# A change to a kernel

A Trainium2 kernel in Tile. Each change is traced through the code before it is run; then its result is given, and at the end why.

## The reference

~~~python
import jax, jax.numpy as jnp
from jax import lax
import numpy as np
D_MODEL = 1024
BATCH = 1
SEQ = 2048
DEPTH = 1
CONV_WIDTH = D_MODEL
CONV_KERNEL = 31
HEAD_DIM = 64
N_Q_HEADS = 16
N_KV_HEADS = 4
GROUP = N_Q_HEADS // N_KV_HEADS
ATTN_WIDTH = N_Q_HEADS * HEAD_DIM
KV_WIDTH = N_KV_HEADS * HEAD_DIM
WINDOW = 128
BLOCK = 128
ROPE_THETA = 10000.0
RMS_EPS = 1e-5
LN_EPS = 1e-5
N_BRANCHES = 2
SECTION_WIDTHS = (
    2 * CONV_WIDTH,
    CONV_WIDTH,
    ATTN_WIDTH,
    KV_WIDTH,
    KV_WIDTH,
    ATTN_WIDTH,
    N_BRANCHES * D_MODEL,
)
SPLIT_POINTS = tuple(int(v) for v in np.cumsum(SECTION_WIDTHS)[:-1])
IN_WIDTH = sum(SECTION_WIDTHS)
kernel_name = "hybrid_conformer_conv_swa_sink_gated_block"
def rmsnorm(x, g):
    xf = x.astype(jnp.float32)
    y = xf * lax.rsqrt(jnp.mean(xf * xf, axis=-1, keepdims=True) + RMS_EPS)
    return (y * g.astype(jnp.float32)).astype(x.dtype)
def layernorm(x, g, b):
    xf = x.astype(jnp.float32)
    mu = jnp.mean(xf, axis=-1, keepdims=True)
    var = jnp.mean(jnp.square(xf - mu), axis=-1, keepdims=True)
    y = (xf - mu) * lax.rsqrt(var + LN_EPS)
    return (y * g.astype(jnp.float32) + b.astype(jnp.float32)).astype(x.dtype)
def rope(t, pos):
    inv_freq = ROPE_THETA ** (-jnp.arange(0, HEAD_DIM, 2, dtype=jnp.float32) / HEAD_DIM)
    ang = pos.astype(jnp.float32)[:, None] * inv_freq[None, :]
    cos = jnp.cos(ang)[None, :, None, :]
    sin = jnp.sin(ang)[None, :, None, :]
    tf = t.astype(jnp.float32)
    t1, t2 = jnp.split(tf, 2, axis=-1)
    out = jnp.concatenate([t1 * cos - t2 * sin, t2 * cos + t1 * sin], axis=-1)
    return out.astype(t.dtype)
def conformer_conv(glu_in, w_dw, b_dw, ln_g, ln_b):
    a, b = jnp.split(glu_in, 2, axis=-1)
    h = a * jax.nn.sigmoid(b)
    h = lax.conv_general_dilated(
        h, w_dw[:, None, :].astype(h.dtype), window_strides=(1,),
        padding=[(CONV_KERNEL - 1, 0)],
        dimension_numbers=("NWC", "WIO", "NWC"),
        feature_group_count=CONV_WIDTH) + b_dw
    h = layernorm(h, ln_g, ln_b)
    return jax.nn.silu(h)
def sliding_window_attention(q, k, v, sinks):
    B, S = q.shape[0], q.shape[1]
    nb = S // BLOCK
    qb = q.reshape(B, nb, BLOCK, N_KV_HEADS, GROUP, HEAD_DIM)
    def band(t):
        tb = t.reshape(B, nb, BLOCK, N_KV_HEADS, HEAD_DIM)
        prev = jnp.pad(tb, ((0, 0), (1, 0), (0, 0), (0, 0), (0, 0)))[:, :-1]
        return jnp.concatenate([prev, tb], axis=2)
    kb, vb = band(k), band(v)
    scores = jnp.einsum("bnqhgd,bnkhd->bnhgqk", qb, kb).astype(jnp.float32) * (HEAD_DIM ** -0.5)
    qi = jnp.arange(BLOCK)[:, None]
    kj = jnp.arange(2 * BLOCK)[None, :]
    rel = qi + BLOCK - kj
    in_window = (rel >= 0) & (rel < WINDOW)
    key_pos = jnp.arange(nb)[:, None, None] * BLOCK - BLOCK + kj[None]
    mask = in_window[None] & (key_pos >= 0)
    scores = jnp.where(mask[None, :, None, None], scores, jnp.float32(-1e30))
    sink = sinks.astype(jnp.float32).reshape(N_KV_HEADS, GROUP)[None, None, :, :, None, None]
    m = jnp.maximum(jnp.max(scores, axis=-1, keepdims=True), sink)
    p = jnp.exp(scores - m)
    denom = jnp.sum(p, axis=-1, keepdims=True) + jnp.exp(sink - m)
    probs = (p / denom).astype(v.dtype)
    out = jnp.einsum("bnhgqk,bnkhd->bnqhgd", probs, vb)
    return out.reshape(B, S, ATTN_WIDTH)
def setup_inputs(seed: int = 0) -> dict:
    key = jax.random.key(seed)
    ks = jax.random.split(key, 13)
    f32 = jnp.float32
    x = jax.random.normal(ks[0], (BATCH, SEQ, D_MODEL), f32)
    norm_g = 1.0 + 0.02 * jax.random.normal(ks[1], (DEPTH, D_MODEL), f32)
    w_in = jax.random.normal(ks[2], (DEPTH, D_MODEL, IN_WIDTH), f32) * D_MODEL ** -0.5
    conv_dw_w = jax.random.normal(ks[3], (DEPTH, CONV_KERNEL, CONV_WIDTH), f32) * CONV_KERNEL ** -0.5
    conv_dw_b = 0.02 * jax.random.normal(ks[4], (DEPTH, CONV_WIDTH), f32)
    conv_ln_g = 1.0 + 0.02 * jax.random.normal(ks[5], (DEPTH, CONV_WIDTH), f32)
    conv_ln_b = 0.02 * jax.random.normal(ks[6], (DEPTH, CONV_WIDTH), f32)
    w_conv_out = jax.random.normal(ks[7], (DEPTH, CONV_WIDTH, D_MODEL), f32) * CONV_WIDTH ** -0.5
    attn_sinks = 0.5 * jax.random.normal(ks[8], (DEPTH, N_Q_HEADS), f32)
    w_attn_out = jax.random.normal(ks[9], (DEPTH, ATTN_WIDTH, D_MODEL), f32) * ATTN_WIDTH ** -0.5
    w_out = jax.random.normal(ks[10], (DEPTH, D_MODEL, D_MODEL), f32) * D_MODEL ** -0.5
    final_norm_g = 1.0 + 0.02 * jax.random.normal(ks[11], (D_MODEL,), f32)
    return {"x": x, "norm_g": norm_g, "w_in": w_in, "conv_dw_w": conv_dw_w,
            "conv_dw_b": conv_dw_b, "conv_ln_g": conv_ln_g, "conv_ln_b": conv_ln_b,
            "w_conv_out": w_conv_out, "attn_sinks": attn_sinks, "w_attn_out": w_attn_out,
            "w_out": w_out, "final_norm_g": final_norm_g}
def reference(x, norm_g, w_in, conv_dw_w, conv_dw_b, conv_ln_g, conv_ln_b,
              w_conv_out, attn_sinks, w_attn_out, w_out, final_norm_g):
    B, S = x.shape[0], x.shape[1]
    pos = jnp.arange(S, dtype=jnp.int32)
    for l in range(DEPTH):
        h = rmsnorm(x, norm_g[l])
        proj = jnp.einsum("bsd,de->bse", h, w_in[l])
        glu_in, conv_gate, q, k, v, attn_gate, merge_logits = jnp.split(proj, SPLIT_POINTS, axis=-1)
        c = conformer_conv(glu_in, conv_dw_w[l], conv_dw_b[l], conv_ln_g[l], conv_ln_b[l])
        y_conv = jnp.einsum("bsc,cd->bsd", c * jax.nn.silu(conv_gate), w_conv_out[l])
        q = rope(q.reshape(B, S, N_Q_HEADS, HEAD_DIM), pos)
        k = rope(k.reshape(B, S, N_KV_HEADS, HEAD_DIM), pos)
        v = v.reshape(B, S, N_KV_HEADS, HEAD_DIM)
        a = sliding_window_attention(q, k, v, attn_sinks[l])
        y_attn = jnp.einsum("bsa,ad->bsd", a * jax.nn.silu(attn_gate), w_attn_out[l])
        gates = jax.nn.sigmoid(merge_logits)
        g_conv, g_attn = jnp.split(gates, 2, axis=-1)
        merged = g_conv * y_conv + g_attn * y_attn
        x = x + jnp.einsum("bsd,de->bse", merged, w_out[l])
    return rmsnorm(x, final_norm_g)
_drawn_inputs = setup_inputs
def setup_inputs(seed=0):
    import zlib
    import numpy as np
    out = dict(_drawn_inputs(seed))
    spreads = {}
    factors = {'norm_g': 8.0,
     'conv_dw_b': 25.215,
     'conv_ln_g': 108.55,
     'conv_ln_b': 106.38,
     'attn_sinks': 200.0,
     'final_norm_g': 22.616}
    for name, (base, spread) in spreads.items():
        noise = np.random.default_rng([zlib.crc32(name.encode()), seed]).standard_normal(out[name].shape)
        drawn = base * np.exp(spread * noise) if base else spread * noise
        out[name] = __import__('jax').numpy.asarray(drawn.astype(out[name].dtype))
    for name, factor in factors.items():
        out[name] = (out[name] * factor).astype(out[name].dtype)
    return out
~~~

## The kernel

This version passes the check below.

~~~python
from collections import deque
from contextlib import ExitStack
from itertools import cycle
import numpy as np
import concourse.bass as bass
import concourse.tile as tile
from concourse import mybir
from concourse._compat import with_exitstack
from concourse.masks import make_identity
F32 = mybir.dt.float32
F32R = mybir.dt.float32r
I32 = mybir.dt.int32
AF = mybir.ActivationFunctionType
ALU = mybir.AluOpType
AX = mybir.AxisListType
P = 128
S = 2048
D = 1024
KC = D // P
T = 1024
NSWEEP = S // T
NB = T // P
TH = 512
TAPS = 31
HALO = TAPS - 1
HD = 64
NH = 16
NKV = 4
GQ = NH // NKV
C_GLU_A, C_GLU_B, C_CGATE, C_Q, C_K, C_V, C_AGATE, C_MC, C_MA = (
    0, 1024, 2048, 3072, 4096, 4352, 4608, 5632, 6656)
HH = HD // 2
E_Q, E_K = 3072 // P, 4096 // P
NR = TAPS + 4
EPS = 1e-5
NEG = -1e30
MM_US = 0.2275
LN_LAT = (9.0, 15.0)
LN_EVERY = 2.4
GLU_AFTER = (0, 4, 8, 12, 16, 20, 24, 28)
CONV_EVERY = 2.0
ATT_EVERY = 13.4
LAT = (16.0, 12.0)
SCALE = HD ** -0.5
@with_exitstack
def hybrid_block(ctx: ExitStack, tc: tile.TileContext, x, par_d, w_in, w_conv, sinks, w_attn, w_out,
                 fin_g, rope_t, out):
    nc = tc.nc
    pe, act, dve, pool = nc.tensor, nc.scalar, nc.vector, nc.gpsimd
    const = ctx.enter_context(tc.tile_pool(name="const", bufs=1))
    slots = ctx.enter_context(tc.tile_pool(name="slots", bufs=1))
    stage = ctx.enter_context(tc.tile_pool(name="stage", bufs=4))
    work = ctx.enter_context(tc.tile_pool(name="work", bufs=2))
    mm_ps = ctx.enter_context(tc.tile_pool(name="mm_ps", bufs=3, space=bass.MemoryType.PSUM))
    tp_ps = ctx.enter_context(tc.tile_pool(name="tp_ps", bufs=3, space=bass.MemoryType.PSUM))
    sc_ps = ctx.enter_context(tc.tile_pool(name="sc_ps", bufs=1, space=bass.MemoryType.PSUM))
    dram = ctx.enter_context(tc.tile_pool(name="dram", bufs=1, space=bass.MemoryType.DRAM))
    x2, out2 = x[0], out[0]
    wout = w_out[0].rearrange("(k p) e -> p k e", p=P)
    def f(ap):
        return ap.bitcast(F32)
    H = [f"h{i}" for i in range(16)]
    A = [f"a{i}" for i in range(16)]
    C = [f"c{i}" for i in range(8)]
    WIDE = set(C) | {"a14", "a15", "h14", "h15"}
    def slot(tag, shape, dt, name):
        n = int(np.prod(shape[1:]))
        full = HALO + T + 2 if tag in WIDE else 1024
        t = slots.tile([P, full], dt, tag=tag, name=name)
        v = t[:, 0:n]
        if len(shape) == 3:
            v = v.rearrange("p (a b) -> p a b", b=shape[2])
        elif len(shape) == 4:
            v = v.rearrange("p (a b c) -> p a b c", b=shape[2], c=shape[3])
        return v
    def t2k(name, dt=F32):
        return work.tile([P, TH], dt, tag="t2k", name=name, bufs=5)
    rot = {}
    def next_of(key, tags):
        rot.setdefault(key, cycle(range(len(tags))))
        return tags[next(rot[key])]
    def load_first(half):
        xs = []
        for j in range(4):
            r0 = (4 * half + j) * P
            xs.append(slot(A[7 * half + j], [P, D], F32, f"xf{half}_{j}"))
            nc.sync.dma_start(out=xs[-1], in_=x2[r0:r0 + P, :])
        return xs
    x_first = load_first(0)
    ident_r = const.tile([P, P], F32R, name="ident_r")
    ident = f(ident_r)
    ident_0 = slot(A[4], [P, P], F32, "ident_0")
    make_identity(nc, ident_0)
    dve.tensor_copy(out=ident_r, in_=ident_0)
    ones_0 = slot(A[5], [P, P], F32, "ones_0")
    dve.memset(ones_0, 1.0 / D)
    ones = const.tile([P, P], F32R, name="ones")
    dve.tensor_copy(out=ones, in_=ones_0)
    causal = const.tile([P, P], F32, name="causal")
    dve.memset(causal, 1.0)
    pool.affine_select(out=causal, in_=causal, pattern=[[-1, P]], compare_op=ALU.is_ge, fill=0.0,
                       base=0, channel_multiplier=1)
    causal_i = causal.bitcast(I32).unsqueeze(1).broadcast_to([P, GQ, P])
    eps = const.tile([P, 2], F32, name="eps_t")
    dve.memset(eps, EPS)
    act.activation(out=eps[:, 1:2], in_=eps[:, 0:1], func=AF.Sqrt)
    eps = eps[:, 0:1]
    sink_bc = const.tile([P, NH], F32, name="sink_bc")
    nsink = const.tile([P, NH], F32, name="nsink")
    nc.sync.dma_start(out=sink_bc, in_=sinks.partition_broadcast(P).rearrange("p o h -> p (o h)"))
    dve.tensor_scalar(out=nsink, in0=sink_bc, scalar1=-1.0, scalar2=None, op0=ALU.mult)
    par = const.tile([P, KC, NR], F32, name="par")
    nc.sync.dma_start(out=par, in_=par_d)
    def tap(c, j):
        return par[:, c, j:j + 1]
    g_norm = par[:, :, TAPS:TAPS + 1]
    def cbias(c):
        return par[:, c, TAPS + 1:TAPS + 2]
    def lng(c):
        return par[:, c, TAPS + 2:TAPS + 3]
    def lnb(c):
        return par[:, c, TAPS + 3:TAPS + 4]
    glu_halo = const.tile([P, KC, HALO], F32, name="glu_halo")
    dve.memset(glu_halo, 0.0)
    spill = {n: dram.tile([NSWEEP * KC, P, T], F32, name=f"d_{n}")
             for n in ("att", "ag", "cg", "ma", "mc")}
    d_q = dram.tile([2, 2, P, S // P, GQ, P], F32, name="d_q")
    d_k = dram.tile([2, 2, P, S], F32, name="d_k")
    v_halo = const.tile([P, NKV, 2, HD], F32R, name="v_halo")
    class Line:
        t = 0.0
        late = []
        bg = deque()
        soon = deque()
        bg_t = 0.0
        every = 2.0
        def spend(self, us):
            self.t += us
            if self.soon:
                self.soon.popleft()()
            while True:
                if self.bg and self.bg_t <= self.t:
                    self.bg.popleft()()
                    self.bg_t += self.every
                    continue
                if not self.bg:
                    self.bg_t = max(self.bg_t, self.t)
                due = sorted((c for c in self.late if c[0] <= self.t), key=lambda c: c[0])
                for c in due:
                    if c[2]():
                        self.late.remove(c)
                        self.step(c[1], c[2])
                        break
                else:
                    return
        def step(self, chain, ok):
            got = next(chain, None)
            if got is not None:
                self.t += got[0]
                self.late.append((self.t + got[1], chain, ok))
        def start(self, chain, ok=lambda: True):
            self.step(chain, ok)
        def after(self, us, chain):
            self.late.append((self.t + us, chain, lambda: True))
        def finish_bg(self):
            while self.bg:
                self.bg.popleft()()
        def finish(self):
            self.finish_bg()
            while self.late:
                self.t = max(self.t, min(c[0] for c in self.late))
                self.spend(0.1)
        def run(self, items):
            held = None
            for item in items:
                item[0]()
                if held is not None:
                    for us in held[1]():
                        self.spend(us)
                held = item
            for us in held[1]():
                self.spend(us)
            self.finish()
    line = Line()
    def split_lo(out_, full, hi, eng):
        eng.tensor_tensor(out=out_, in0=full, in1=f(hi), op=ALU.subtract)
    def load_w(src, name):
        parts = []
        for kh in range(2):
            raw = stage.tile([P, 4, P], F32, tag="raw", name=f"raw_{name}{kh}")
            nc.sync.dma_start(out=raw, in_=src[:, 4 * kh:4 * kh + 4, :])
            hi = stage.tile([P, 4, P], F32R, tag="whi", name=f"whi_{name}{kh}")
            lo = stage.tile([P, 4, P], F32R, tag="wlo", name=f"wlo_{name}{kh}")
            act.copy(hi, raw)
            split_lo(lo, raw, hi, pool)
            parts.append((hi, lo))
        return lambda k: (parts[k // 4][0][:, k % 4, :], parts[k // 4][1][:, k % 4, :])
    def project(src, rhs, name, evac, halves=(0, 1)):
        got = {}
        def prefetch():
            got["w"] = load_w(src, name)
        def blocks():
            for half in halves:
                ps = mm_ps.tile([P, TH], F32, tag="mm", name=f"mm_{name}{half}")
                for k in range(KC):
                    whi, wlo = got["w"](k)
                    r = rhs(k, half)
                    for i, (a, b) in enumerate(((whi, r[:, 0, :]), (whi, r[:, 1, :]), (wlo, r[:, 0, :]))):
                        pe.matmul(out=ps, lhsT=a, rhs=b, start=(k == 0 and i == 0),
                                  stop=(k == KC - 1 and i == 2))
                    if k == KC - 1:
                        evac(half, ps)
                    yield 3 * MM_US
        def by_halves():
            return [project(src, rhs, f"{name}{h}", evac, (h,)) for h in range(2)]
        return prefetch, blocks, by_halves
    def put_split(dst, src32, lo_eng):
        act.copy(dst[:, 0, :], src32)
        split_lo(dst[:, 1, :], src32, dst[:, 0, :], lo_eng)
    def make_tiles(tags, half, name):
        return [slot(tags[half * 8 + k], [P, 2, TH], F32R, f"{name}{half}_{k}") for k in range(KC)]
    raw_tags = cycle(("raw", "whi", "wlo"))
    def raw_tile(name):
        return stage.tile([P, TH], F32, tag=next(raw_tags), name=name)
    def build_h(s, b, tiles):
        r0 = s * T + b * P
        xt, ss = [], work.tile([P, 2], F32, tag="ss", name=f"ss{s}_{b}")
        for i in range(2):
            xh = raw_tile(f"x{s}_{b}_{i}")
            nc.sync.dma_start(out=xh, in_=x2[r0:r0 + P, i * TH:(i + 1) * TH])
            act.activation(out=t2k(f"sq{s}_{b}_{i}"), in_=xh, func=AF.Square,
                           accum_out=ss[:, i:i + 1])
            xt.append(xh)
        rs = work.tile([P, 2], F32, tag="rs", name=f"rs{s}_{b}")
        dve.tensor_tensor(out=rs[:, 0:1], in0=ss[:, 0:1], in1=ss[:, 1:2], op=ALU.add)
        act.activation(out=rs[:, 1:2], in_=rs[:, 0:1], func=AF.Sqrt, bias=eps, scale=1.0 / D)
        dve.reciprocal(out=rs[:, 0:1], in_=rs[:, 1:2])
        for i in range(2):
            dve.tensor_scalar(out=xt[i], in0=xt[i], scalar1=rs[:, 0:1], scalar2=None, op0=ALU.mult)
        yield 0.0, 8.0
        for i in range(2):
            tp = tp_ps.tile([P, 4, P], F32, tag="tp", name=f"tpx{s}_{b}_{i}")
            for j in range(4):
                pe.transpose(out=tp[:, j, :], in_=xt[i][:, j * P:(j + 1) * P], identity=ident)
            hs = t2k(f"hs{s}_{b}_{i}").rearrange("p (a b) -> p a b", b=P)
            dve.tensor_tensor(out=hs, in0=tp, in1=g_norm[:, 4 * i:4 * i + 4, :].broadcast_to([P, 4, P]),
                              op=ALU.mult)
            c0 = (b % 4) * P
            for j in range(4):
                dst = tiles[4 * i + j]
                act.copy(dst[:, 0, c0:c0 + P], hs[:, j, :])
                split_lo(dst[:, 1, c0:c0 + P], hs[:, j, :], dst[:, 0, c0:c0 + P], dve)
            yield 0.44, (1.0 if i == 0 else 0.0)
    h_tags = [H, H[8:16] + A[0:8]]
    a_tags = [A, H[0:8] + A[8:16]]
    ht = [make_tiles(h_tags[0], 0, "hT0_"), None]
    def build_h_first(half, xs):
        ss = work.tile([P, 2, 4], F32, tag="ss0", name=f"ssf{half}")
        for j in range(4):
            xt = xs[j]
            sq = slot(C[j], [P, D], F32, f"sqf{half}_{j}")
            act.activation(out=sq, in_=xt, func=AF.Square, accum_out=ss[:, 0, j:j + 1])
            act.activation(out=ss[:, 1, j:j + 1], in_=ss[:, 0, j:j + 1], func=AF.Sqrt, bias=eps,
                           scale=1.0 / D)
            dve.reciprocal(out=ss[:, 0, j:j + 1], in_=ss[:, 1, j:j + 1])
            dve.tensor_scalar(out=xt, in0=xt, scalar1=ss[:, 0, j:j + 1], scalar2=None, op0=ALU.mult)
        yield 0.0, 6.0
        if half == 1:
            ht[1] = make_tiles(h_tags[0], 1, "hT0_")
        for k in range(KC):
            tp = tp_ps.tile([P, 4, P], F32, tag="tp", name=f"tpf{half}_{k}")
            for j in range(4):
                pe.transpose(out=tp[:, j, :], in_=xs[j][:, k * P:(k + 1) * P], identity=ident)
            d = ht[half][k].rearrange("p a (j t) -> p a j t", t=P)
            act.activation(out=d[:, 0], in_=tp, func=AF.Copy, scale=g_norm[:, k, :])
            dve.scalar_tensor_tensor(out=d[:, 1], in0=tp, scalar=g_norm[:, k, :], in1=f(d[:, 0]),
                                     op0=ALU.mult, op1=ALU.subtract)
            yield 0.44, 0.8
    def program():
        for s in range(NSWEEP):
            yield from sweep(s)
    def sweep(s):
        AT, HT = a_tags[s], h_tags[s]
        hT = ht if s == 0 else list(ht)
        def h_rhs(k, half):
            return hT[half][k]
        glu_slot = [C[7], C[6], C[5], C[4], AT[14], AT[15], C[7], AT[14]]
        glu, cv, conv_done = {}, {}, []
        csum = work.tile([P, T], F32, tag="ln0", name=f"csum{s}", bufs=1)
        def conv_ops(c):
            ops = []
            def first():
                cv[c] = slot(C[c], [P, T], F32, f"cv{s}_{c}")
                dve.tensor_scalar(out=cv[c], in0=glu[c][:, 0:T], scalar1=tap(c, 0), scalar2=cbias(c),
                                  op0=ALU.mult, op1=ALU.add)
            def nxt(j):
                dve.scalar_tensor_tensor(out=cv[c], in0=glu[c][:, j:j + T], scalar=tap(c, j),
                                         in1=cv[c], op0=ALU.mult, op1=ALU.add)
                if j == TAPS - 1:
                    if not conv_done:
                        pool.tensor_copy(out=csum, in_=cv[c])
                    else:
                        pool.tensor_tensor(out=csum, in0=csum, in1=cv[c], op=ALU.add)
                    conv_done.append(c)
                    if len(conv_done) == KC:
                        line.start(ln_chain())
            ops.append(first)
            for j in range(1, TAPS):
                ops.append(lambda j=j: nxt(j))
            return ops
        def glu_items(c):
            def ev_b(half, ps):
                if half == 0:
                    glu[c] = slot(glu_slot[c], [P, HALO + T], F32, f"glu{s}_{c}")
                    pool.tensor_copy(out=glu[c][:, 0:HALO], in_=glu_halo[:, c, :])
                o = HALO + half * TH
                act.activation(out=glu[c][:, o:o + TH], in_=ps, func=AF.Sigmoid)
            def ev_a(half, ps):
                g = glu[c][:, HALO + half * TH:HALO + (half + 1) * TH]
                dve.tensor_tensor(out=g, in0=ps, in1=g, op=ALU.mult)
                if half == 1:
                    if s + 1 < NSWEEP:
                        pool.tensor_copy(out=glu_halo[:, c, :], in_=glu[c][:, T:T + HALO])
                    line.bg.extend(conv_ops(c))
            return [project(w_in[C_GLU_B // P + c], h_rhs, f"gb{s}_{c}", ev_b),
                    project(w_in[C_GLU_A // P + c], h_rhs, f"ga{s}_{c}", ev_a)]
        def gate_item(kind, col, func, e):
            def ev(half, ps):
                g = t2k(f"{kind}{s}_{e}_{half}")
                act.activation(out=g, in_=ps, func=func)
                nc.sync.dma_start(out=spill[kind][s * KC + e, :, half * TH:(half + 1) * TH], in_=g)
            return project(w_in[col // P + e], h_rhs, f"{kind}{s}_{e}", ev)
        def load_gate(kind, e, half):
            g = t2k(f"l{kind}{s}_{e}_{half}")
            nc.sync.dma_start(out=g, in_=spill[kind][s * KC + e, :, half * TH:(half + 1) * TH])
            return g
        cs = {}
        def load_rope():
            for half in range(2):
                cs[half] = slot(AT[11 + half], [P, 2, TH], F32, f"cs{s}_{half}")
                t0 = s * T + half * TH
                nc.sync.dma_start(out=cs[half], in_=rope_t[:, :, t0:t0 + TH])
        def rope_items(name, e, store):
            first = {}
            def ev_a(half, ps):
                t = first[half] = slot(AT[4 + half], [P, 2, TH], F32, f"ra{s}_{name}_{half}")
                dve.tensor_tensor(out=t[:, 0, :], in0=ps, in1=cs[half][:, 0, :], op=ALU.mult)
                dve.tensor_tensor(out=t[:, 1, :], in0=ps, in1=cs[half][:, 1, :], op=ALU.mult)
            def ev_b(half, ps):
                a = first[half]
                b = slot(AT[6], [P, 2, TH], F32, f"rb{s}_{name}_{half}")
                dve.tensor_tensor(out=b[:, 1, :], in0=ps, in1=cs[half][:, 1, :], op=ALU.mult)
                dve.tensor_tensor(out=b[:, 0, :], in0=ps, in1=cs[half][:, 0, :], op=ALU.mult)
                pool.tensor_tensor(out=a[:, 0, :], in0=a[:, 0, :], in1=b[:, 1, :], op=ALU.subtract)
                pool.tensor_tensor(out=a[:, 1, :], in0=a[:, 1, :], in1=b[:, 0, :], op=ALU.add)
                for i in range(2):
                    hl = slot(next_of("hl", AT[7:11]), [P, 2, TH], F32R, f"hl{s}_{name}_{half}_{i}")
                    put_split(hl, a[:, i, :], dve)
                    store(i, half, f(hl))
            return [project(w_in[e], h_rhs, f"{name}a{s}", ev_a),
                    project(w_in[e + 1], h_rhs, f"{name}b{s}", ev_b)]
        def store_k(i, half, hl):
            t0 = s * T + half * TH
            nc.sync.dma_start(out=d_k[:, i, :, t0:t0 + TH].rearrange("a p t -> p a t"), in_=hl)
        def store_q(r):
            def store(i, half, hl):
                b0 = s * NB + 4 * half
                for a in range(2):
                    nc.sync.dma_start(out=d_q[a, i, :, b0:b0 + 4, r, :],
                                      in_=hl[:, a, :].rearrange("p (b t) -> p b t", t=P))
            return store
        vt = {}
        def v_item(i):
            def chain(half, vs):
                yield 0.0, 7.0
                tp = tp_ps.tile([P, 4, P], F32, tag="tp", name=f"tpv{s}_{i}_{half}")
                for j in range(4):
                    pe.transpose(out=tp[:, j, :], in_=vs[:, j * P:(j + 1) * P], identity=ident)
                for j in range(2):
                    bp = 2 * half + j
                    if i == 0:
                        vt[bp] = slot(AT[bp], [P, 2, NKV, 2 * HD], F32R, f"vt{s}_{bp}")
                    src = tp[:, 2 * j:2 * j + 2, :].rearrange("p b (g d) -> p b g d", d=HD)
                    hi, lo = (vt[bp][:, :, 2 * i:2 * i + 2, a * HD:(a + 1) * HD] for a in range(2))
                    act.copy(hi, src)
                    split_lo(lo, src, hi, dve)
                yield 0.44, 0.0
            def ev(half, ps):
                vs = t2k(f"vs{s}_{i}_{half}")
                act.copy(vs, ps)
                line.start(chain(half, vs))
            return project(w_in[C_V // P + i], h_rhs, f"v{i}{s}", ev)
        def v_of(g, b):
            if b < 0:
                return v_halo[:, g]
            return vt[b // 2][:, b % 2, g, :]
        done, qk = {}, {}
        def load_qk(n):
            if n >= NKV * NB:
                return
            g, b = divmod(n, NB)
            blk = s * NB + b
            t = slot(next_of("qk", AT[11:14]), [P, 2, 4 * P], F32R, f"qk{s}_{n}")
            q, k = t[:, 0, :].rearrange("p (r t) -> p r t", t=P), t[:, 1, :].rearrange("p (a t) -> p a t", a=2)
            qk[n] = (q, k)
            fs = slice(g * HH, (g + 1) * HH)
            for i in range(4):
                nc.sync.dma_start(out=f(q[i * HH:(i + 1) * HH]), in_=d_q[i // 2, i % 2, fs, blk, :, :])
            k0 = max(blk - 1, 0) * P
            nk = (blk + 1) * P - k0
            for i in range(4):
                nc.sync.dma_start(out=f(k[i * HH:(i + 1) * HH, :, 2 * P - nk:]),
                                  in_=d_k[:, i % 2, fs, k0:k0 + nk].rearrange("a p t -> p a t"))
        def attention(n):
            g, b = divmod(n, NB)
            u = f"{s}_{g}_{b}"
            blk = s * NB + b
            first = blk == 0
            q, k = qk.pop(n)
            load_qk(n + 1)
            sc = sc_ps.tile([P, GQ, 2, P], F32, tag="sc", name=f"sc{u}")
            for h in range(GQ):
                for j in range(2):
                    if first:
                        o, r = sc[:, h, 1, :], k[:, j, P:]
                    else:
                        o, r = sc[:, h], k[:, j]
                    pe.matmul(out=o, lhsT=q[:, h, :], rhs=r, start=(j == 0), stop=(j == 1))
            ss = slot(next_of("ss", AT[4:7]), [P, 1024], F32, f"ss{u}")
            sb = ss[:, 0:512].rearrange("p (h q) -> p h q", q=P)
            oT = ss[:, 512:768].rearrange("p (a q) -> p a q", q=P)
            if first:
                pool.memset(sb, NEG)
            else:
                act.copy(sb, sc[:, :, 0, :])
            dve.copy_predicated(out=sb, mask=causal_i, data=sc[:, :, 1, :])
            st = work.tile([P, 6, GQ], F32, tag="st", name=f"st{u}", bufs=3)
            mx, ngm, es, den, rinv, dlt = (st[:, i, :] for i in range(6))
            hd = slice(g * GQ, (g + 1) * GQ)
            dve.tensor_reduce(out=mx, in_=sb, axis=AX.X, op=ALU.max, negate=True)
            dve.scalar_tensor_tensor(out=ngm, in0=mx, scalar=SCALE, in1=nsink[:, hd], op0=ALU.mult,
                                     op1=ALU.min)
            dve.tensor_tensor(out=dlt, in0=sink_bc[:, hd], in1=ngm, op=ALU.add)
            act.activation(out=es, in_=dlt, func=AF.Exp)
            for h in range(GQ):
                act.activation(out=sb[:, h, :], in_=sb[:, h, :], func=AF.Exp, scale=SCALE,
                               bias=ngm[:, h:h + 1], accum_out=den[:, h:h + 1])
            dve.tensor_tensor(out=den, in0=den, in1=es, op=ALU.add)
            dve.reciprocal(out=rinv, in_=den)
            pool.tensor_tensor(out=sb, in0=sb, in1=rinv.unsqueeze(2).broadcast_to([P, GQ, P]), op=ALU.mult)
            yield 0.96, LAT[0]
            tpp = tp_ps.tile([P, GQ, P], F32, tag="tp", name=f"tpp{u}")
            for h in range(GQ):
                pe.transpose(out=tpp[:, h, :], in_=sb[:, h, :], identity=ident)
            pt = slot(next_of("pt", AT[7:9]), [P, 2, GQ, P], F32R, f"pt{u}")
            act.copy(pt[:, 0], tpp)
            split_lo(pt[:, 1], tpp, pt[:, 0], dve)
            if first:
                seq = [(v_of(g, b), pt)]
            else:
                pc = slot(next_of("pc", AT[9:11]), [P, 2, GQ, P], F32R, f"pc{u}")
                for i in range(2):
                    pool.affine_select(out=pc[:, i], in_=f(pt[:, i]), pattern=[[0, GQ], [1, P]],
                                       compare_op=ALU.is_ge, fill=0.0, base=0, channel_multiplier=-1)
                    pool.affine_select(out=pt[:, i], in_=f(pt[:, i]), pattern=[[0, GQ], [-1, P]],
                                       compare_op=ALU.is_gt, fill=0.0, base=0, channel_multiplier=1)
                seq = [(v_of(g, b), pc), (v_of(g, b - 1), pt)]
            yield 0.44, LAT[1]
            ov = tp_ps.tile([P, GQ, P], F32, tag="tp", name=f"ov{u}")
            nm = 2 * len(seq)
            for i in range(nm):
                vv, pp = seq[i // 2]
                pe.matmul(out=ov, lhsT=vv, rhs=pp[:, i % 2], start=(i == 0), stop=(i == nm - 1))
            ovp = ov.rearrange("p (i r) q -> p i r q", r=2)
            for r, own, other in ((0, slice(0, HD), slice(HD, P)), (1, slice(HD, P), slice(0, HD))):
                act.copy(oT[own], ovp[other, :, r, :])
                dve.tensor_tensor(out=oT[own], in0=ovp[own, :, r, :], in1=oT[own], op=ALU.add)
            nc.sync.dma_start(
                out=spill["att"][s * KC + 2 * g:s * KC + 2 * g + 2, :, b * P:(b + 1) * P].rearrange(
                    "c p q -> p c q"),
                in_=oT)
            done[n] = True
            if n == NKV * NB - 1 and s + 1 < NSWEEP:
                pool.tensor_copy(out=v_halo, in_=f(vt[NB // 2 - 1][:, 1]).rearrange(
                    "p g (a d) -> p g a d", d=HD))
            yield nm * MM_US, 0.0
        def start_attention():
            load_qk(0)
            for n in range(NKV * NB):
                line.after(8.0 + n * ATT_EVERY, attention(n))
        ln = {}
        def ln_parts(src, name):
            parts = []
            for half in range(2):
                full = src[:, half * TH:(half + 1) * TH]
                hi, lo = (t2k(f"{name}{p}{s}_{half}", F32R) for p in "hl")
                act.copy(hi, full)
                split_lo(lo, full, hi, dve)
                parts.append((hi, lo))
            return parts
        def ln_stats(parts, name):
            st = sc_ps.tile([P, T], F32, tag="sc", name=f"{name}{s}")
            for half in range(2):
                for i in range(2):
                    pe.matmul(out=st[:, half * TH:(half + 1) * TH], lhsT=ones, rhs=parts[half][i],
                              start=(i == 0), stop=(i == 1))
            return st
        def ln_center(c):
            dve.tensor_tensor(out=cv[c], in0=cv[c], in1=ln["mu"], op=ALU.subtract)
            if c == 0:
                ln["v"] = work.tile([P, T], F32, tag="ln0", name=f"vsum{s}", bufs=1)
            for half in range(2):
                hs = slice(half * TH, (half + 1) * TH)
                if c == 0:
                    act.activation(out=ln["v"][:, hs], in_=cv[c][:, hs], func=AF.Square)
                else:
                    q = t2k(f"sq{s}_{c}_{half}")
                    act.activation(out=q, in_=cv[c][:, hs], func=AF.Square)
                    dve.tensor_tensor(out=ln["v"][:, hs], in0=ln["v"][:, hs], in1=q, op=ALU.add)
        def ln_recip(i):
            r = ln["r"][:, i * (T // 4):(i + 1) * (T // 4)]
            dve.reciprocal(out=r, in_=r)
        def ln_apply(c):
            dve.tensor_tensor(out=cv[c], in0=cv[c], in1=ln["r"], op=ALU.mult)
            act.activation(out=cv[c], in_=cv[c], func=AF.Silu, scale=lng(c), bias=lnb(c))
        def ln_chain():
            parts = ln_parts(csum, "csum")
            yield 0.0, LN_LAT[0]
            st = ln_stats(parts, "lnmu")
            ln["mu"] = slot(AT[15], [P, T], F32, f"mu{s}")
            act.copy(ln["mu"], st)
            line.every = LN_EVERY
            line.bg.extend([lambda c=c: ln_center(c) for c in range(KC)])
            line.bg.append(lambda: line.start(ln_chain2()))
            yield 4 * MM_US, 0.0
        def ln_chain2():
            parts = ln_parts(ln["v"], "vsum")
            yield 0.0, LN_LAT[1]
            st = ln_stats(parts, "lnvar")
            ln["r"] = slot(AT[14], [P, T], F32, f"rstd{s}")
            act.activation(out=ln["r"], in_=st, func=AF.Sqrt, bias=eps)
            work_ops = [lambda i=i: ln_recip(i) for i in range(4)]
            work_ops += [lambda c=c: ln_apply(c) for c in range(KC)]
            work_ops.append(lambda: ln.update(done=True))
            line.bg.extendleft(reversed(work_ops))
            yield 4 * MM_US, 0.0
        gates = [gate_item("ag", C_AGATE, AF.Silu, e) for e in range(KC)]
        gates += [gate_item("cg", C_CGATE, AF.Silu, e) for e in range(KC)]
        gates += [gate_item("ma", C_MA, AF.Sigmoid, e) for e in range(KC)]
        gates += [gate_item("mc", C_MC, AF.Sigmoid, e) for e in range(KC)]
        line.every = CONV_EVERY
        others = rope_items("k", E_K, store_k) + [v_item(i) for i in range(2)]
        for r in range(GQ):
            others += rope_items(f"q{r}_", E_Q + 2 * r, store_q(r))
        nqkv = len(others)
        others += gates
        glu_after = list(GLU_AFTER)
        load_rope()
        if s == 0:
            halves = [item[2]() for item in glu_items(0) + others[:1]]
            halves[0][0][0]()
            xs = load_first(1)
            for _ in build_h_first(0, x_first):
                pass
            line.start(build_h_first(1, xs))
            for half in range(2):
                for i, item in enumerate(halves):
                    yield ((lambda: None) if half == i == 0 else item[half][0],) + item[half][1:]
            glu_after.pop(0)
        for i, item in enumerate(others):
            if glu_after and i == glu_after[0]:
                glu_after.pop(0)
                items = glu_items(KC - 1 - len(glu_after))
                yield from items
            if s or i:
                yield item
            if i == nqkv:
                start_attention()
        aT, uT = [[None] * KC, [None] * KC], []
        def gated(dst, kind, e, half, other):
            g = load_gate(kind, e, half)
            dve.tensor_tensor(out=g, in0=g, in1=other(), op=ALU.mult)
            put_split(dst, g, dve)
        def a_op(e, h):
            aT[h][e] = slot(AT[8 * h + e], [P, 2, TH], F32R, f"aT{s}_{h}_{e}")
            gated(aT[h][e], "ag", e, h, lambda: load_gate("att", e, h))
        a_ops = [lambda e=e, h=h: a_op(e, h) for h in range(2) for e in range(KC)]
        u_ops = [lambda e=e, h=h: gated(uT[h][e], "cg", e, h, lambda: cv[e][:, h * TH:(h + 1) * TH])
                 for e in range(KC) for h in range(2)]
        def tail_chain(ops):
            line.bg.extend(ops)
            return
            yield
        def start_tail():
            line.late.append((line.t, tail_chain(a_ops[:14]), lambda: NKV * NB - 1 in done))
            line.late.append((line.t, tail_chain(a_ops[14:]), lambda: "done" in ln))
        def start_u():
            uT.extend(make_tiles(HT, h, f"uT{s}_") for h in range(2))
            line.bg.extend(u_ops)
        mp = {}
        def ya_item(e, first):
            def ev(half, ps):
                if half == 0:
                    mp[e] = slot(C[e], [P, T], F32, f"mp{s}_{e}")
                g = load_gate("ma", e, half)
                dve.tensor_tensor(out=mp[e][:, half * TH:(half + 1) * TH], in0=ps, in1=g, op=ALU.mult)
            prefetch, blocks, _ = project(w_attn[e], lambda k, half: aT[half][k],
                                       f"ya{s}_{e}", ev)
            if not first:
                return prefetch, blocks
            def first_blocks():
                line.finish()
                start_u()
                yield from blocks()
            return prefetch, first_blocks
        mT = []
        def yc_item(e):
            def ev(half, ps):
                if not mT:
                    mT.extend(make_tiles(AT, h, f"mT{s}_") for h in range(2))
                g = load_gate("mc", e, half)
                dve.tensor_tensor(out=g, in0=ps, in1=g, op=ALU.mult)
                pool.tensor_tensor(out=g, in0=g, in1=mp[e][:, half * TH:(half + 1) * TH], op=ALU.add)
                put_split(mT[half][e], g, dve)
            return project(w_conv[e], lambda k, half: uT[half][k], f"yc{s}_{e}", ev)
        start_tail()
        yield ya_item(0, True)
        for e in range(1, KC):
            yield ya_item(e, False)
        for e in range(KC):
            yield yc_item(e)
        gb = work.tile([P, D], F32, tag="ln0", name=f"gb{s}", bufs=1)
        nc.sync.dma_start(out=gb, in_=fin_g.partition_broadcast(P))
        y, yss = {}, {}
        nxt_h = s + 1 < NSWEEP
        if nxt_h:
            ht[:] = [make_tiles(h_tags[s + 1], 0, f"hT{s + 1}_"), None]
        wo = {}
        def load_wo(n, k):
            raw = raw_tile(f"rawo{s}_{n}_{k}")
            nc.sync.dma_start(out=raw, in_=wout[:, k, n * TH:(n + 1) * TH])
            w = slot(C[k], [P, 2, TH], F32R, f"wo{s}_{n}_{k}")
            act.copy(w[:, 0, :], raw)
            split_lo(w[:, 1, :], raw, w[:, 0, :], dve)
            wo[(n, k)] = w
        def finish_block(n, b, ps):
            r0 = s * T + b * P
            ns = slice(n * TH, (n + 1) * TH)
            dve.tensor_tensor(out=y[b][:, ns], in0=ps, in1=y[b][:, ns], op=ALU.add)
            act.activation(out=t2k(f"ysq{s}_{n}_{b}"), in_=y[b][:, ns], func=AF.Square,
                           accum_out=yss[b][:, n:n + 1])
            if n == 0:
                return
            rs = work.tile([P, 2], F32, tag="rs", name=f"yrs{s}_{b}")
            dve.tensor_tensor(out=rs[:, 0:1], in0=yss[b][:, 0:1], in1=yss[b][:, 1:2], op=ALU.add)
            act.activation(out=rs[:, 1:2], in_=rs[:, 0:1], func=AF.Sqrt, bias=eps, scale=1.0 / D)
            dve.reciprocal(out=rs[:, 0:1], in_=rs[:, 1:2])
            parts = 2 if s == NSWEEP - 1 and b == NB - 1 else 1
            for i in range(parts):
                cols = slice(i * D // parts, (i + 1) * D // parts)
                dve.scalar_tensor_tensor(out=y[b][:, cols], in0=y[b][:, cols], scalar=rs[:, 0:1],
                                         in1=gb[:, cols], op0=ALU.mult, op1=ALU.mult)
                nc.sync.dma_start(out=out2[r0:r0 + P, cols], in_=y[b][:, cols])
        def out_item(n, b):
            r0 = s * T + b * P
            def prefetch():
                if n == 0:
                    y[b] = slot(HT[b], [P, T], F32, f"y{s}_{b}")
                    nc.sync.dma_start(out=y[b], in_=x2[r0:r0 + P, :])
                    yss[b] = work.tile([P, 2], F32, tag="yss", name=f"yss{s}_{b}", bufs=NB)
            def blocks():
                ps = mm_ps.tile([P, TH], F32, tag="mm", name=f"o{s}_{n}_{b}")
                c0 = (b % 4) * P
                for k in range(KC):
                    m, w = mT[b // 4][k], wo[(n, k)]
                    for i, (a, r) in enumerate(((m[:, 0], w[:, 0]), (m[:, 0], w[:, 1]), (m[:, 1], w[:, 0]))):
                        pe.matmul(out=ps, lhsT=a[:, c0:c0 + P], rhs=r, start=(k == 0 and i == 0),
                                  stop=(k == KC - 1 and i == 2))
                    if n == 0 and b == NB - 1:
                        load_wo(1, k)
                    if k == KC - 1:
                        finish_block(n, b, ps)
                    yield 3 * MM_US
                if nxt_h:
                    if n == 0 and b % 2 == 1:
                        line.start(build_h(s + 1, b // 2, ht[0]))
                    if n == 1 and 3 <= b < 7:
                        if b == 3:
                            ht[1] = make_tiles(h_tags[s + 1], 1, f"hT{s + 1}_")
                        line.start(build_h(s + 1, b + 1, ht[1]))
            return prefetch, blocks
        line.soon.extend([lambda k=k: load_wo(0, k) for k in range(KC)])
        for n in range(2):
            for b in range(NB):
                yield out_item(n, b)
    line.run(program())
def tiles_of(w, cols):
    return np.ascontiguousarray(w[:, cols].reshape(KC, P, -1, P).transpose(2, 1, 0, 3))
def columns():
    cols = np.arange(7680)
    half = np.arange(HH)
    q = [C_Q + (g * GQ + r) * HD + i * HH + half for r in range(GQ) for i in range(2) for g in range(NKV)]
    k = [C_K + g * HD + i * HH + half for i in range(2) for g in range(NKV)]
    cols[C_Q:C_K], cols[C_K:C_V] = np.concatenate(q), np.concatenate(k)
    return cols
def rope_tables():
    inv = (10000.0 ** (-np.arange(0, HD, 2, dtype=np.float32) / np.float32(HD)).astype(np.float64))
    inv = inv.astype(np.float32)
    ang = (np.arange(S, dtype=np.float32)[:, None] * inv[None, :]).astype(np.float32)
    c = np.cos(ang.astype(np.float64)).astype(np.float32)
    n = np.sin(ang.astype(np.float64)).astype(np.float32)
    return np.ascontiguousarray(np.tile(np.stack([c.T, n.T], 1), (NKV, 1, 1)))
def kernel(**inputs):
    import concourse.bacc as _bacc
    from concourse.bass_utils import run_bass_kernel_spmd as _run
    nc = _bacc.Bacc("TRN2", target_bir_lowering=False, num_devices=1)
    a = {n: np.asarray(v) for n, v in inputs.items()}
    rows = np.concatenate([a["conv_dw_w"][0], a["norm_g"], a["conv_dw_b"], a["conv_ln_g"], a["conv_ln_b"]])
    allc = np.arange(D)
    given = [
        ("x", a["x"]),
        ("par", rows.reshape(NR, KC, P).transpose(2, 1, 0)),
        ("w_in", tiles_of(a["w_in"][0], columns())),
        ("w_conv_out", tiles_of(a["w_conv_out"][0], allc)),
        ("attn_sinks", a["attn_sinks"]),
        ("w_attn_out", tiles_of(a["w_attn_out"][0], allc)),
        ("w_out", a["w_out"]),
        ("final_norm_g", a["final_norm_g"]),
        ("rope", rope_tables()),
    ]
    arrays, args = {}, []
    for name, a in given:
        a = np.ascontiguousarray(a)
        arrays[f"in_{name}_dram"] = a
        args.append(nc.dram_tensor(f"in_{name}_dram", a.shape, F32, kind="ExternalInput").ap())
    args.append(nc.dram_tensor("out_0_dram", (1, S, D), F32, kind="ExternalOutput").ap())
    with tile.TileContext(nc) as tc:
        with tc.manual_schedule(engines={nc.tensor.engine}):
            hybrid_block(tc, *args)
    r = _run(nc, [arrays], core_ids=[0])
    return r.results[0]["out_0_dram"]
~~~

## The check

Each version is built for the chip and then run in the instruction-level simulator with its race detector on. The run must end, and the outputs must be finite and agree with the reference within bounds. A version can fail by a data race, a semaphore race, a deadlock, NaN or inf, wrong values, a read of memory that it has not written, or a refusal by the build. The simulator fills memory that was never written with NaN and refuses most reads of bytes that still belong to an earlier tile. Tile gives a tile its slot at its first write; tiles of one tag take their slots in the order in which the code first writes them, while other ready work may be reordered; a deadlock over slots is found when the kernel is built.

## Change 1, to the kernel above

~~~diff
--- before.py
+++ after.py
@@ -35,12 +35,12 @@
 EPS = 1e-5
 NEG = -1e30
 MM_US = 0.2275
-LN_LAT = (9.0, 15.0)
+LN_LAT = (14.0, 30.0)
 LN_EVERY = 2.4
 GLU_AFTER = (0, 4, 8, 12, 16, 20, 24, 28)
-CONV_EVERY = 2.0
-ATT_EVERY = 13.4
-LAT = (16.0, 12.0)
+CONV_EVERY = 2.4
+ATT_EVERY = 14.5
+LAT = (22.0, 14.0)
 SCALE = HD ** -0.5
 @with_exitstack
 def hybrid_block(ctx: ExitStack, tc: tile.TileContext, x, par_d, w_in, w_conv, sinks, w_attn, w_out,
@@ -400,7 +400,7 @@
                 return
             g, b = divmod(n, NB)
             blk = s * NB + b
-            t = slot(next_of("qk", AT[11:14]), [P, 2, 4 * P], F32R, f"qk{s}_{n}")
+            t = slot(next_of("qk", AT[11:13]), [P, 2, 4 * P], F32R, f"qk{s}_{n}")
             q, k = t[:, 0, :].rearrange("p (r t) -> p r t", t=P), t[:, 1, :].rearrange("p (a t) -> p a t", a=2)
             qk[n] = (q, k)
             fs = slice(g * HH, (g + 1) * HH)
@@ -426,7 +426,7 @@
                     else:
                         o, r = sc[:, h], k[:, j]
                     pe.matmul(out=o, lhsT=q[:, h, :], rhs=r, start=(j == 0), stop=(j == 1))
-            ss = slot(next_of("ss", AT[4:7]), [P, 1024], F32, f"ss{u}")
+            ss = slot(next_of("ss", AT[4:7] + AT[13:14]), [P, 1024], F32, f"ss{u}")
             sb = ss[:, 0:512].rearrange("p (h q) -> p h q", q=P)
             oT = ss[:, 512:768].rearrange("p (a q) -> p a q", q=P)
             if first:
@@ -434,7 +434,7 @@
             else:
                 act.copy(sb, sc[:, :, 0, :])
             dve.copy_predicated(out=sb, mask=causal_i, data=sc[:, :, 1, :])
-            st = work.tile([P, 6, GQ], F32, tag="st", name=f"st{u}", bufs=3)
+            st = work.tile([P, 6, GQ], F32, tag="st", name=f"st{u}", bufs=4)
             mx, ngm, es, den, rinv, dlt = (st[:, i, :] for i in range(6))
             hd = slice(g * GQ, (g + 1) * GQ)
             dve.tensor_reduce(out=mx, in_=sb, axis=AX.X, op=ALU.max, negate=True)
@@ -447,7 +447,8 @@
                                bias=ngm[:, h:h + 1], accum_out=den[:, h:h + 1])
             dve.tensor_tensor(out=den, in0=den, in1=es, op=ALU.add)
             dve.reciprocal(out=rinv, in_=den)
-            pool.tensor_tensor(out=sb, in0=sb, in1=rinv.unsqueeze(2).broadcast_to([P, GQ, P]), op=ALU.mult)
+            for h in range(GQ):
+                act.activation(out=sb[:, h, :], in_=sb[:, h, :], func=AF.Copy, scale=rinv[:, h:h + 1])
             yield 0.96, LAT[0]
             tpp = tp_ps.tile([P, GQ, P], F32, tag="tp", name=f"tpp{u}")
             for h in range(GQ):
@@ -459,11 +460,10 @@
                 seq = [(v_of(g, b), pt)]
             else:
                 pc = slot(next_of("pc", AT[9:11]), [P, 2, GQ, P], F32R, f"pc{u}")
-                for i in range(2):
-                    pool.affine_select(out=pc[:, i], in_=f(pt[:, i]), pattern=[[0, GQ], [1, P]],
-                                       compare_op=ALU.is_ge, fill=0.0, base=0, channel_multiplier=-1)
-                    pool.affine_select(out=pt[:, i], in_=f(pt[:, i]), pattern=[[0, GQ], [-1, P]],
-                                       compare_op=ALU.is_gt, fill=0.0, base=0, channel_multiplier=1)
+                pool.affine_select(out=pc, in_=f(pt), pattern=[[0, 2], [0, GQ], [1, P]],
+                                   compare_op=ALU.is_ge, fill=0.0, base=0, channel_multiplier=-1)
+                pool.affine_select(out=pt, in_=f(pt), pattern=[[0, 2], [0, GQ], [-1, P]],
+                                   compare_op=ALU.is_gt, fill=0.0, base=0, channel_multiplier=1)
                 seq = [(v_of(g, b), pc), (v_of(g, b - 1), pt)]
             yield 0.44, LAT[1]
             ov = tp_ps.tile([P, GQ, P], F32, tag="tp", name=f"ov{u}")
@@ -487,7 +487,7 @@
         def start_attention():
             load_qk(0)
             for n in range(NKV * NB):
-                line.after(8.0 + n * ATT_EVERY, attention(n))
+                line.after(22.0 + n * ATT_EVERY, attention(n))
         ln = {}
         def ln_parts(src, name):
             parts = []
@@ -499,11 +499,11 @@
                 parts.append((hi, lo))
             return parts
         def ln_stats(parts, name):
-            st = sc_ps.tile([P, T], F32, tag="sc", name=f"{name}{s}")
+            st = []
             for half in range(2):
+                st.append(mm_ps.tile([P, TH], F32, tag="mm", name=f"{name}{s}_{half}"))
                 for i in range(2):
-                    pe.matmul(out=st[:, half * TH:(half + 1) * TH], lhsT=ones, rhs=parts[half][i],
-                              start=(i == 0), stop=(i == 1))
+                    pe.matmul(out=st[half], lhsT=ones, rhs=parts[half][i], start=(i == 0), stop=(i == 1))
             return st
         def ln_center(c):
             dve.tensor_tensor(out=cv[c], in0=cv[c], in1=ln["mu"], op=ALU.subtract)
@@ -528,7 +528,8 @@
             yield 0.0, LN_LAT[0]
             st = ln_stats(parts, "lnmu")
             ln["mu"] = slot(AT[15], [P, T], F32, f"mu{s}")
-            act.copy(ln["mu"], st)
+            for half in range(2):
+                act.copy(ln["mu"][:, half * TH:(half + 1) * TH], st[half])
             line.every = LN_EVERY
             line.bg.extend([lambda c=c: ln_center(c) for c in range(KC)])
             line.bg.append(lambda: line.start(ln_chain2()))
@@ -538,7 +539,8 @@
             yield 0.0, LN_LAT[1]
             st = ln_stats(parts, "lnvar")
             ln["r"] = slot(AT[14], [P, T], F32, f"rstd{s}")
-            act.activation(out=ln["r"], in_=st, func=AF.Sqrt, bias=eps)
+            for half in range(2):
+                act.activation(out=ln["r"][:, half * TH:(half + 1) * TH], in_=st[half], func=AF.Sqrt, bias=eps)
             work_ops = [lambda i=i: ln_recip(i) for i in range(4)]
             work_ops += [lambda c=c: ln_apply(c) for c in range(KC)]
             work_ops.append(lambda: ln.update(done=True))
@@ -568,14 +570,14 @@
                     yield ((lambda: None) if half == i == 0 else item[half][0],) + item[half][1:]
             glu_after.pop(0)
         for i, item in enumerate(others):
+            if i == nqkv:
+                start_attention()
             if glu_after and i == glu_after[0]:
                 glu_after.pop(0)
                 items = glu_items(KC - 1 - len(glu_after))
                 yield from items
             if s or i:
                 yield item
-            if i == nqkv:
-                start_attention()
         aT, uT = [[None] * KC, [None] * KC], []
         def gated(dst, kind, e, half, other):
             g = load_gate(kind, e, half)
~~~

### Trace

1. The hunks, in order.
   - The constants `LN_LAT`, `CONV_EVERY`, `ATT_EVERY` and `LAT` grow, which moves emission points only.
   - `qk` rotates over `AT[11:13]` (two slots instead of three).
   - `ss` rotates over `AT[4:7] + AT[13:14]` (four slots).
   - `st` goes to bufs=4.
   - The normalisation by `rinv` moves from one pool op to four ScalarE `Copy` activations.
   - The `affine_select` loop becomes two instructions with a leading `[0, 2]` dim.
   - The first attention delay goes from 8.0 to 22.0.
   - `ln_stats` moves from the `sc` tag to two `mm` tiles, and its two readers are split by half.
   - `start_attention()` moves from after `yield item` to the head of the loop body.

2. Slot `AT[13]`. Does an older user collide with `ss` there? `load_rope` uses `AT[11]` and `AT[12]`, rope items use `AT[4..10]`, and glu and LN use `AT[14]` and `AT[15]`. Only the old `qk` list and later `aT` (`AT[8*h+e]`, tag 13) touch it. `a_ops` 0 to 12 take tags 0 to 12 and a_op 13 takes tag 13, all gated on `NKV * NB - 1 in done`. This closes.

3. Two `qk` slots. `attention(n)` pops n and calls `load_qk(n + 1)`. The slot taken belonged to n-1, whose score matmuls stand earlier in PE order. For n=0, slot 11 holds n=0 and slot 12 takes n=1; at n=1 slot 11 is reused after the matmuls of n=0. No cycle is seen. The first use of `AT[11]` follows `cs[0]`, whose last readers are the rope evacuations; this ordering returns in step 9.

4. ScalarE normalisation. `act.activation(... func=AF.Copy, scale=rinv[:, h:h + 1])` takes a [128, 1] fp32 scale, which the Trainium skill allows for ScalarE as a per-partition pointer operand. `rinv` is written by `dve.reciprocal` one line above, and Tile orders the two engines through the access. Sums and values match the old broadcast multiply. It closes.

5. The merged `affine_select`. `pt` and `pc` are [P, 2, GQ, P]; the pattern lists 2, GQ and P counts, with step 0 on the first two. The predicate is the same for both i: q - k >= 0 for `pc`, and k - q > 0 for `pt`. Pool reads and writes SBUF only. `pc` is read from `pt` before `pt` is overwritten in place, in the written order, and the in-place write is elementwise as before. It closes.

6. LN statistics in `mm`. Banks: `mm` 3, `tp` 3, `sc` 2 KiB x 2 = 2 banks, a total of 8, unchanged. Each half is [P, 512] fp32, one bank, with start on i=0 and stop on i=1. During `ln_stats` one `mm` tile of the interrupted projection may be open, leaving two for `st[0]` and `st[1]`. Their earlier owners are evacuated by instructions already written. `act.copy` and `Sqrt` read each half separately, so `mu` and `rstd` are fully written. A question remains over `t2k`: `ln_parts` holds four of five buffers for 14 or 30 us. In 30 us about 5.5 projection halves (24 x 0.2275 = 5.46 us each) may each want a `t2k` gate tile. The fifth buffer frees after its DMA store if slots come from a free pool, which is how allocation is described; a strict rotation would be dangerous. This is a possible risk, not a shown one.

7. Conv pacing. One channel takes 31 x 2.4 = 74.4 us, against about 65 us between glu arrivals (six items of 10.92 us). The backlog grows, yet glu 7 into `AT[14]` arrives near 7 x 65 + 22 = 477 us, while the conv of glu 4 ends near 22 + 5 x 74.4 = 394 us. glu 6 into C[7] likewise arrives long after conv 0. It closes.

8. The move of `start_attention()`. Does every producer of `d_q` and `d_k` for block 0 stand before `load_qk(0)`? `Line.run` does `item[0]()`, then runs the blocks of `held`, the previous item, then sets `held = item`. The blocks of a yielded item therefore run only after the generator has been resumed and has yielded the next one. The `others` list is: 0 and 1 the k pair, 2 and 3 v, 4/5 q0, 6/7 q1, 8/9 q2, 10/11 q3, so `nqkv` = 12.
   - Item 11 is yielded; `run` calls its prefetch, runs the blocks of item 10, and holds item 11.
   - The generator resumes with i=12. Its first statement is now `start_attention()`, which calls `load_qk(0)` at once.
   - Only afterwards is a glu item yielded, its prefetch run, and then item 11's blocks run.

   In the old code two glu items and item 12 were yielded before the call, so item 11 had finished.

9. What item 11 writes. It is the second half of `rope_items("q3_", ...)`, so its `ev_b` calls `store(i, half, f(hl))`, and `store_q(3)` writes `d_q[a, i, :, b0:b0 + 4, 3, :]`. No other line writes r=3. `load_qk(0)` issues `in_=d_q[i // 2, i % 2, fs, blk, :, :]` with blk=0, covering r=0..3. For s=0 the r=3 bytes of block 0 have never been written at that point. Tile tracks the load as preceding the store, so it makes the store wait for the load, not the reverse. For s=1 blk is 8, and sweep 0 filled only blocks 0 to 7, so the same hole appears. `AT[11]` is also claimed for qk while `cs[0]` is still needed by item 11's `ev_b`, which adds a second conflict over that tag: a release of `cs[0]` waits for reads that stand later in the code.

10. Could the 22.0 us delay cover this? It delays `attention(n)` only; `load_qk(0)` runs immediately. `load_qk(1)` comes 22 us later, after item 11's 10.92 us, so n=1 onward is sound. For n=0, the load of `q[:, 3, :]` reads NaN fill.

11. Weighing the faults. The early read of `d_q` r=3 is certain on every schedule, since it is fixed by the order of the generator. The `t2k` question and the claim on `AT[11]` before `cs[0]`'s last reads could alternatively show as a slot deadlock at build, because the q load would wait for `cs[0]`, whose last reader (item 11) stands later in the code. Item 11's matmuls do not depend on `load_qk(0)`, but its store into `d_q` follows the load, and the rope multiplies do not need that store, so no closed cycle is evident. The forecast is a read of DRAM never written, with NaN following as its consequence.

Verdict before the run: it reads memory that it has not written, or goes out of bounds (chance of passing: 4 in 100).

### Result

The version produced NaN or inf.

~~~text
NonfiniteError: d_q_118 has 4096 nan elements, 25%
~~~

## Trying a fix

Steps 8 and 9 found it: 4096 of the 32 x 4 x 128 = 16384 elements of one `d_q` load are the unwritten r=3 quarter, the stated 25%. The call must follow item 11's blocks, thus the first glu yield; both sweeps share this line.

~~~diff
--- before.py
+++ after.py
@@ -571,10 +571,11 @@
             glu_after.pop(0)
         for i, item in enumerate(others):
-            if i == nqkv:
-                start_attention()
             if glu_after and i == glu_after[0]:
                 glu_after.pop(0)
                 items = glu_items(KC - 1 - len(glu_after))
-                yield from items
+                yield items[0]
+                if i == nqkv:
+                    start_attention()
+                yield items[1]
             if s or i:
                 yield item
~~~

Resuming after `items[0]` means item 11's blocks, with both halves' `store_q(3)`, have been written, so `load_qk(0)` follows every store and every reader of `cs`. `nqkv` is 12, which is in `GLU_AFTER`. The call comes one 10.92 us item later; the last attention should still be written about 24 us before `line.finish()`, and after the variance statistics. The remaining risk is the four `t2k` buffers held for 30 us, which a free pool tolerates. Chance of passing: 80 in 100.

The patched version passed the check.

The run confirms that the patched order passes; it was not run on a chip. The patch cures the fault: the loads now follow the stores that they need. It gives up one of the three yields by which the change moved the call forward: the call now waits for item 11's blocks. The call now sits inside the glu branch, so it depends on `nqkv` being in `GLU_AFTER`; otherwise attention would not be started. The forecast's 24 us margin is an estimate that the run does not measure, and no hunk was tested alone.

## Why change 1 failed

A load in generator order takes only what was stored before it: Tile orders a store that is written later after the load, so a late store cannot fill it. Before the change the call stood after `yield item`, and the last q3 blocks had already run.

A chip would meet the fault too (not run): by the code, head r = 3 of group 0 would be computed from whatever bytes DRAM held, in the first block of each sweep. The rule comes from the code's generator order; the NaN fill is the checker's.

The trace in hindsight. Steps 8 and 9 decided it. The trace expected an unwritten read with NaN as its consequence; the run reported the NaN elements themselves.

Step 2 is false in "Only the old `qk` list and later `aT`" for `AT[13]`: `make_tiles(AT, h, f"mT{s}_")` takes all sixteen tags, so `mT` uses it too, later than attention.

Step 7 is false in "The backlog grows" once attention runs: each attention block adds up to 2.31 us to `line.t`, one about every 14.5 us, so glu arrivals come near 78 us apart, more than the 74.4 us of one channel. Its conclusion stands.

The slot deadlock left open in steps 9 and 11 is settled, since the failing version was built and run. The patched version also lacks the early claim on `AT[11]`. It passed with the same `t2k` holding as step 6 doubted.

To carry over. When a call that issues loads is moved inside a generator whose driver runs each item's blocks one yield late, work out which item is still held at the new point and whether it writes what the loads read; a delay on the consumers does not delay the loads.
